# A change to a kernel

A Trainium2 kernel in Tile. Each change is traced through the code before it is run; then its result is given, and at the end why.

## The inputs

From the reference program:

~~~python
D_MODEL = 1024
BATCH = 1
SEQ = 512
DEPTH = 1
DEC_BATCH = 1
DEC_SEQ = 512
PAST_LEN = 128
A_HEADS = 8
A_KV_HEADS = 2
A_HEAD_DIM = 64
WINDOW = 128
BLOCK = 128
B_HEADS = 8
Q_LORA = 256
KV_LORA = 128
QK_NOPE = 64
QK_ROPE = 32
V_HEAD = 64
D_FF = 2816
CONV_W = 3
ROPE_THETA = 10000.0
EPS = 1e-6
NEG_INF = -1e30
A_Q = A_HEADS * A_HEAD_DIM
A_KV = A_KV_HEADS * A_HEAD_DIM
B_QK = QK_NOPE + QK_ROPE
IN_SPLITS = (A_Q, A_Q + A_KV, A_Q + 2 * A_KV, A_Q + 2 * A_KV + Q_LORA, A_Q + 2 * A_KV + Q_LORA + KV_LORA, A_Q + 2 * A_KV + Q_LORA + KV_LORA + QK_ROPE, A_Q + 2 * A_KV + Q_LORA + KV_LORA + QK_ROPE + D_MODEL)
IN_TOTAL = A_Q + 2 * A_KV + Q_LORA + KV_LORA + QK_ROPE + 2 * D_MODEL
kernel_name = 'hybrid_swa_mla_convffn_adaln_encoder'
_drawn_inputs = setup_inputs
def setup_inputs(seed: int = 0) -> dict:
    key = jax.random.key(seed)
    ks = jax.random.split(key, 32)
    f32 = jnp.float32
    def nrm(k, shape, fan_in):
        return jax.random.normal(k, shape, f32) * (fan_in ** -0.5)
    def gain(k, shape):
        return 1.0 + 0.1 * jax.random.normal(k, shape, f32)
    def small(k, shape, scale):
        return scale * jax.random.normal(k, shape, f32)
    L = DEPTH
    return {
        'x_prompt': jax.random.normal(ks[0], (BATCH, SEQ, D_MODEL), f32),
        'x_sample': jax.random.normal(ks[1], (DEC_BATCH, DEC_SEQ, D_MODEL), f32),
        'c_prompt': jax.random.normal(ks[2], (BATCH, D_MODEL), f32),
        'c_sample': jax.random.normal(ks[3], (DEC_BATCH, D_MODEL), f32),
        'w_ada': nrm(ks[4], (L, D_MODEL, 6 * D_MODEL), D_MODEL),
        'b_ada': small(ks[5], (L, 6 * D_MODEL), 0.02),
        'g_attn': gain(ks[6], (L, D_MODEL)),
        'w_in': nrm(ks[7], (L, D_MODEL, IN_TOTAL), D_MODEL),
        'gq_a': gain(ks[8], (L, A_HEAD_DIM)),
        'gk_a': gain(ks[9], (L, A_HEAD_DIM)),
        'sink_a': small(ks[10], (L, A_HEADS), 0.5),
        'g_cq': gain(ks[11], (L, Q_LORA)),
        'w_uq': nrm(ks[12], (L, Q_LORA, B_HEADS * B_QK), Q_LORA),
        'g_ckv': gain(ks[13], (L, KV_LORA)),
        'w_ukv': nrm(ks[14], (L, KV_LORA, B_HEADS * (QK_NOPE + V_HEAD)), KV_LORA),
        'gq_b': gain(ks[15], (L, B_QK)),
        'gk_b': gain(ks[16], (L, B_QK)),
        'w_o_a': nrm(ks[17], (L, A_Q, D_MODEL), A_Q),
        'w_o_b': nrm(ks[18], (L, B_HEADS * V_HEAD, D_MODEL), B_HEADS * V_HEAD),
        'w_out': nrm(ks[19], (L, D_MODEL, D_MODEL), D_MODEL),
        'g_ffn': gain(ks[20], (L, D_MODEL)),
        'w_up': nrm(ks[21], (L, D_MODEL, 2 * D_FF), D_MODEL),
        'conv_w': nrm(ks[22], (L, CONV_W, 2 * D_FF), CONV_W),
        'conv_b': small(ks[23], (L, 2 * D_FF), 0.02),
        'w_down': nrm(ks[24], (L, D_FF, D_MODEL), D_FF),
    }
def setup_inputs(seed=0):
    import zlib
    import numpy as np
    out = dict(_drawn_inputs(seed))
    spreads = {}
    factors = {'g_attn': 3.547,
     'gq_a': 8.0,
     'gk_a': 8.0,
     'sink_a': 8.0,
     'g_cq': 8.0,
     'g_ckv': 3.028,
     'gq_b': 8.0,
     'gk_b': 8.0,
     'conv_b': 4.791}
    for name, (base, spread) in spreads.items():
        noise = np.random.default_rng([zlib.crc32(name.encode()), seed]).standard_normal(out[name].shape)
        drawn = base * np.exp(spread * noise) if base else spread * noise
        out[name] = __import__('jax').numpy.asarray(drawn.astype(out[name].dtype))
    for name, factor in factors.items():
        out[name] = (out[name] * factor).astype(out[name].dtype)
    return out
~~~

## The kernel

This version passes the check below. Parts that the changes do not touch are left out, as marked.

~~~python
from contextlib import ExitStack
import concourse.bass as bass
import concourse.tile as tile
from concourse import mybir
from concourse.masks import make_identity
from concourse._compat import with_exitstack
F32 = mybir.dt.float32
F32R = mybir.dt.float32r
BF16 = mybir.dt.bfloat16
AF = mybir.ActivationFunctionType
ALU = mybir.AluOpType
AX = mybir.AxisListType
PSUM = bass.MemoryType.PSUM
DRAM = bass.MemoryType.DRAM
D = 1024
NB = 2
S = 512
TOK = NB * S
NT = S // 128
KD = D // 128
AH, AKV, AD = 8, 2, 64
QL, KVL = 256, 128
BH, NOPE, ROPE, VH = 8, 64, 32, 64
BQK = NOPE + ROPE
ZA = AH * AD + 2 * AKV * AD
ZB = QL + KVL + ROPE
ZW = ZA + ZB
ZC = ((0, ZB), (ZB, 384), (ZB + 384, 384))
PW = 2 * (BQK + BQK + VH)
GW = 4 * AD + 2 * AD
FF = 2816
NP = FF // 128
EPS = 1e-6
BIG = -1e30
@with_exitstack
def encoder_block(ctx, tc, x, c_t, w_ada0, b_col, w_ada, b_ada, cols, w_z, w_g, gains, tabs, sink,
                  w_uq, w_ukv, w_o, w_out, w_up, conv, w_down, out):
    nc = tc.nc
    V, A, G, PE, SY = nc.vector, nc.scalar, nc.gpsimd, nc.tensor, nc.sync
    const = ctx.enter_context(tc.tile_pool(name="const", bufs=1))
    dram = ctx.enter_context(tc.tile_pool(name="dram", bufs=1, space=DRAM))
    qa_d = dram.tile([TOK, AKV, GW], F32, name="qa_d")
    qb_d = dram.tile([TOK, BH // 2, PW], F32, name="qb_d")
    gate_d = dram.tile([NB, KD, 128, 2, S], F32, name="gate_d")
    o_d = dram.tile([NB, 8, 128, S], F32, name="o_d")
    g_d = dram.tile([NB, NP, 128, S], F32, name="g_d")
    x1_d = dram.tile([TOK, D], F32, name="x1_d")
    gt_d = dram.tile([2, NB, D], F32, name="gt_d")
    ident = const.tile([128, 128], F32, name="ident")
    make_identity(nc, ident)
    colt = const.tile([128, 16], F32, name="colt")
    SY.dma_start(colt, cols)
    mod = const.tile([128, 48, NB], F32, name="mod")
    a1 = const.tile([128, KD, NB], F32, name="a1")
    a2 = const.tile([128, KD, NB], F32, name="a2")
    gcol = const.tile([128, 2], F32, name="gcol")
    V.memset(gcol, 1.0)
    SY.dma_start(gcol[0:NOPE, 0:1], gains[2 * AD:2 * AD + NOPE].unsqueeze(1))
    SY.dma_start(gcol[0:NOPE, 1:2], gains[2 * AD + BQK:2 * AD + BQK + NOPE].unsqueeze(1))
    def split_pool(hi, lo, raw):
        G.tensor_scalar(out=hi, in0=raw, scalar1=1.0, scalar2=0.0, op0=ALU.mult, op1=ALU.add)
        G.tensor_sub(lo, raw, hi.bitcast(F32))
    def split_fast(hi, lo, raw):
        A.copy(hi, raw)
        V.tensor_sub(lo, raw, hi.bitcast(F32))
    def mm3(ps, lh, ll, rh, rl, first, last):
        PE.matmul(ps, lhsT=lh, rhs=rh, start=first, stop=False)
        PE.matmul(ps, lhsT=lh, rhs=rl, start=False, stop=False)
        PE.matmul(ps, lhsT=ll, rhs=rh, start=False, stop=last)
    def rsqrt(pool, a, width):
        y = pool.tile([128, 16], F32, name="rsq_y", bufs=2)[:, :width]
        u = pool.tile([128, 16], F32, name="rsq_u", bufs=2)[:, :width]
        A.activation(y, a, AF.Sqrt)
        V.reciprocal(y, y)
        V.tensor_mul(u, a, y)
        V.tensor_mul(u, u, y)
        V.tensor_scalar(out=u, in0=u, scalar1=-0.5, scalar2=1.5, op0=ALU.mult, op1=ALU.add)
        V.tensor_mul(a, y, u)
    def mean_eps(a, ss, n):
        V.tensor_scalar(out=a, in0=ss, scalar1=1.0 / n, scalar2=EPS, op0=ALU.mult, op1=ALU.add)
    def bcast(ap, dim, shape):
        return ap.unsqueeze(dim).broadcast_to(shape)
    def modulated(pool, pst, xts, b, a, sh, h_hi, h_lo, k):
        ps = pst.tile([128, S], F32, name="pst")
        for j in range(NT):
            PE.transpose(ps[:, j * 128:(j + 1) * 128], xts[j](k), ident)
        tmp = pool.tile([128, S], F32, name="tmp", bufs=2)
        A.activation(tmp, ps, AF.Identity, scale=a[:, k, b:b + 1], bias=mod[:, sh + k, b:b + 1])
        V.tensor_copy(h_hi[:, k, :], tmp)
        V.tensor_sub(h_lo[:, k, :], tmp, h_hi[:, k, :].bitcast(F32))
    hp = ctx.enter_context(tc.tile_pool(name="hp", bufs=4))
    def hblk(name, shape=None, dt=F32R):
        return hp.tile(shape or [128, KD, S], dt, name=name, tag="h")
# ... lines 94 to 97 left out
    with ExitStack() as st:
        zp = st.enter_context(tc.tile_pool(name="zp", bufs=1))
        psz = st.enter_context(tc.tile_pool(name="psz", bufs=2, space=PSUM))
        psa = st.enter_context(tc.tile_pool(name="psa", bufs=1, space=PSUM))
        c_in = zp.tile([128, KD, NB], F32, name="c_in")
        SY.dma_start(c_in, c_t)
        c_s = zp.tile([128, KD, 32], F32, name="c_s")
        G.memset(c_s, 0.0)
        A.activation(c_s[:, :, 0:NB], c_in, AF.Silu)
        bcol = zp.tile([128, 2 * KD], F32, name="bcol")
        SY.dma_start(bcol, b_col)
        def ada():
            for part in range(2):
                br = zp.tile([128, 512], F32, name="br")
                SY.dma_start(br, b_ada[part])
                ps = psa.tile([128, 512], F32, name="psa")
                for k in range(KD):
                    w = zp.tile([128, KD, 4, 64], F32, name="w_ada", bufs=3).rearrange("p a b c -> p (a b c)")
                    SY.dma_start(w, w_ada[part, k])
                    for j in range(4):
                        PE.matmul(ps[32 * j:32 * j + 32, :], lhsT=c_s[:, k, :], rhs=w[:, 512 * j:512 * (j + 1)],
                                  start=k == 0, stop=k == KD - 1)
                    yield
                row = br
                V.tensor_add(row, ps, br)
                pt = psa.tile([128, 512], F32, name="psa")
# ... lines 124 to 132 left out
            for b in range(NB):
                V.scalar_tensor_tensor(out=a2[:, :, b], in0=mod[:, 32:32 + KD, b], scalar=1.0,
                                       in1=colt[:, KD:2 * KD], op0=ALU.add, op1=ALU.mult)
        def table(tc_, ts_, off, dim, g0):
            SY.dma_start(tc_, tabs[:, off:off + dim].rearrange("(i p) d -> p i d", p=128))
            SY.dma_start(ts_, tabs[:, off + dim:off + 2 * dim].rearrange("(i p) d -> p i d", p=128))
            g = zp.tile([128, dim], F32, name="g_tab", bufs=2)
            SY.dma_start(g, gains[g0:g0 + dim].partition_broadcast(128))
            h = dim // 2
            V.tensor_mul(tc_, tc_, bcast(g, 1, [128, NT, dim]))
            V.tensor_mul(ts_[:, :, 0:h], ts_[:, :, 0:h], bcast(g[:, h:dim], 1, [128, NT, h]))
            V.tensor_mul(ts_[:, :, h:dim], ts_[:, :, h:dim], bcast(g[:, 0:h], 1, [128, NT, h]))
        urs = st.enter_context(ExitStack())
        ur = urs.enter_context(tc.tile_pool(name="ur", bufs=1, side="right"))
        tcb = ur.tile([128, NT, 2, ROPE], F32, name="tcb")
        tsb = ur.tile([128, NT, 2, ROPE], F32, name="tsb")
        for m in range(2):
            table(tcb[:, :, m], tsb[:, :, m], 2 * AD, ROPE, 2 * AD + m * BQK + NOPE)
        tca = zp.tile([128, NT, 2, AD], F32, name="tca")
        tsa = zp.tile([128, NT, 2, AD], F32, name="tsa")
        for m in range(2):
            table(tca[:, :, m], tsa[:, :, m], 0, AD, (1 - m) * AD)
        gbc = ur.tile([128, QL + KVL], F32, name="gbc")
        SY.dma_start(gbc, gains[2 * AD + 2 * BQK:2 * AD + 2 * BQK + QL + KVL].partition_broadcast(128))
        uq = ur.tile([128, 2, 2, BH * BQK], F32R, name="uq")
        ukv = ur.tile([128, 2, BH * 128], F32R, name="ukv")
        def weights(c0, cw, k0=0, n=KD):
            tiles = []
            for k in range(k0, k0 + n, 2):
                raw = zp.tile([128, 2, ZB], F32, name="wz_raw", bufs=2)
                SY.dma_start(raw[:, :, :cw], w_z[:, k:k + 2, c0:c0 + cw])
                for j in range(2):
                    w = zp.tile([128, 2, ZB], F32R, name="wz", bufs=10)
                    split_pool(w[:, 0, :cw], w[:, 1, :cw], raw[:, j, :cw])
                    tiles.append(w)
            return tiles
        with ExitStack() as s0:
            wk = s0.enter_context(tc.tile_pool(name="t0", bufs=1, side="right"))
            pst = s0.enter_context(tc.tile_pool(name="pst", bufs=3, space=PSUM))
            pz2 = s0.enter_context(tc.tile_pool(name="pz2", bufs=2, space=PSUM))
            xn = [None] * (2 * NT)
            def norm(t):
                xt = wk.tile([128, D], F32, name="xt", bufs=2 * NT)
                SY.dma_start(xt, x[t * 128:(t + 1) * 128, :])
                ss = wk.tile([128, 2], F32, name="ss", bufs=4)
                for q in range(2):
                    junk = wk.tile([128, S], F32, name="tmp", bufs=2)
                    A.activation(junk, xt[:, q * S:(q + 1) * S], AF.Square, accum_out=ss[:, q:q + 1])
                r = wk.tile([128, 1], F32, name="r", bufs=4)
                V.tensor_add(r, ss[:, 0:1], ss[:, 1:2])
                mean_eps(r, r, D)
                rsqrt(wk, r, 1)
                V.tensor_scalar(out=xt, in0=xt, scalar1=r, scalar2=None, op0=ALU.mult)
                xn[t] = lambda k, xt=xt: xt[:, k * 128:(k + 1) * 128]
            for t in range(NT):
                norm(t)
            tiles = []
            acc = [(psz if t < 2 else pz2).tile([128, 512], F32, name="psz" if t < 2 else "pz2") for t in range(NT)]
            cw = ZC[0][1]
            for k in range(KD):
                w = zp.tile([128, KD, 4, 64], F32, name="w_ada", bufs=3)
# ... lines 194 to 198 left out
                ps = psa.tile([128, 64], F32, name="psa")
# ... lines 200 to 203 left out
                row = wk.tile([128, 64], F32, name="row0", bufs=2)
                V.tensor_copy(row, ps)
                pt = psa.tile([64, 128], F32, name="psa")
# ... lines 207 to 212 left out
                V.scalar_tensor_tensor(out=a1[:, k, :], in0=mod[:, KD + k, :], scalar=1.0,
                                       in1=colt[:, k:k + 1].broadcast_to([128, NB]), op0=ALU.add, op1=ALU.mult)
                modulated(wk, pst, xn[:NT], 0, a1, 0, h_hi[0], h_lo[0], k)
                for t in range(NT):
# ... lines 217 to 221 left out
            for k in range(4):
                rw = zp.tile([128, 2, ZB], F32, name="wz_raw", bufs=2).rearrange("p a n -> p (a n)")
# ... lines 224 to 231 left out
            for t in range(NT):
                zo = zp.tile([128, ZB], F32, name="zo", bufs=4)
                A.copy(zo[:, :cw], acc[t][:, :cw])
                zfirst.append(zo)
        with ExitStack() as s0:
            bst = s0.enter_context(ExitStack())
            wk = bst.enter_context(tc.tile_pool(name="prepb", bufs=1))
            ppr = bst.enter_context(tc.tile_pool(name="ppr", bufs=1, space=PSUM))
            ppq = bst.enter_context(tc.tile_pool(name="ppq", bufs=2, space=PSUM))
            def rope(eng, out_, src, tc_, ts_, shape, dim, nm, bufs=1):
                h = dim // 2
                ix = (slice(None),) * (len(shape) - 1)
                t1 = wk.tile(shape, F32, name=f"t1{nm}", tag="t1" if dim == AD else "t1" + nm, bufs=bufs)
                t2 = wk.tile(shape, F32, name=f"t2{nm}", tag="t2" if dim == AD else "t2" + nm, bufs=bufs)
                eng.tensor_mul(t1, src, tc_)
                eng.tensor_mul(t2[ix + (slice(0, h),)], src[ix + (slice(h, dim),)], ts_[ix + (slice(0, h),)])
                eng.tensor_mul(t2[ix + (slice(h, dim),)], src[ix + (slice(0, h),)], ts_[ix + (slice(h, dim),)])
                eng.tensor_add(out_, t1, t2)
            def z_tile(t, tiles, cw):
                b, i = divmod(t, NT)
                sl = slice(i * 128, (i + 1) * 128)
                ps = psz.tile([128, 512], F32, name="psz")
                for k in range(KD):
                    mm3(ps[:, :cw], h_hi[b][:, k, sl], h_lo[b][:, k, sl], tiles[k][:, 0, :cw], tiles[k][:, 1, :cw],
                        k == 0, k == KD - 1)
                zo = zp.tile([128, ZB], F32, name="zo", bufs=4)
                A.copy(zo[:, :cw], ps[:, :cw])
                return zo
            def prep_b(t, zt):
                i = t % NT
                ss = wk.tile([128, 3], F32, name="ssb", bufs=3)
                for j, (c0, c1) in enumerate(((0, QL), (QL, QL + KVL), (QL + KVL, ZB))):
                    jc = wk.tile([128, QL], F32, name="jc", tag="t1", bufs=1)
                    A.activation(jc[:, :c1 - c0], zt[:, c0:c1], AF.Square, accum_out=ss[:, j:j + 1])
                rc = wk.tile([128, 2], F32, name="rc", bufs=2)
# ... lines 267 to 269 left out
                cn = wk.tile([128, QL + KVL], F32, name="cn", bufs=2)
# ... lines 271 to 273 left out
                kr = wk.tile([128, ROPE], F32, name="kr", bufs=3)
                rope(G, kr, zt[:, QL + KVL:ZB], tcb[:, i, 1], tsb[:, i, 1], [128, ROPE], ROPE, "kr")
                pt = ppr.tile([128, 3, 128], F32, name="ppr")
                for j in range(3):
                    PE.transpose(pt[:, j, :], cn[:, j * 128:(j + 1) * 128], ident)
                ct = wk.tile([128, 2, 3, 128], F32R, name="ct", bufs=2)
                A.copy(ct[:, 0], pt)
                V.tensor_sub(ct[:, 1], pt, ct[:, 0].bitcast(F32))
                yield
                pq = ppq.tile([128, 2, 512], F32, name="ppq")
                HW_ = BH * BQK // 2
                for hf in range(2):
                    for k in range(2):
                        cs = slice(hf * HW_, (hf + 1) * HW_)
                        mm3(pq[:, hf, :HW_], ct[:, 0, k], ct[:, 1, k], uq[:, 0, k, cs], uq[:, 1, k, cs], k == 0, k == 1)
                pk = ppq.tile([128, 2, 512], F32, name="ppq")
                for hf in range(2):
                    cs = slice(hf * 512, (hf + 1) * 512)
                    mm3(pk[:, hf], ct[:, 0, 2], ct[:, 1, 2], ukv[:, 0, cs], ukv[:, 1, cs], True, True)
                qf = wk.tile([128, BH, BQK], F32, name="qf", bufs=2)
                kf = wk.tile([128, BH, BQK], F32, name="kf", bufs=2)
                vf = wk.tile([128, BH, VH], F32, name="vf", bufs=2)
# ... lines 296 to 300 left out
                sb = wk.tile([128, 2, BH], F32, name="sb", bufs=2)
                sq = wk.tile([128, BH, BQK], F32, name="sq", bufs=2)
                A.activation(sq, qf, AF.Square)
                V.reduce_sum(sb[:, 0], sq, axis=AX.X)
                sk_ = wk.tile([128, BH, BQK], F32, name="sq", bufs=2)[:, :, 0:NOPE]
                A.activation(sk_, kf[:, :, 0:NOPE], AF.Square)
                V.reduce_sum(sb[:, 1], sk_, axis=AX.X)
                V.tensor_scalar(out=sb[:, 1], in0=sb[:, 1], scalar1=ss[:, 2:3], scalar2=None, op0=ALU.add)
                sbf = sb.rearrange("p a h -> p (a h)")
                mean_eps(sbf, sbf, BQK)
                rsqrt(wk, sbf, 2 * BH)
                V.tensor_scalar(out=sb[:, 0], in0=sb[:, 0], scalar1=BQK ** -0.5, scalar2=None, op0=ALU.mult)
                shr = [128, BH, ROPE]
                qr = qf[:, :, NOPE:BQK]
# ... lines 315 to 321 left out
            def prep_a(t, zt, part):
                i = t % NT
                n = 6 if part else 4
                zh = zt[:, :n * AD].rearrange("p (h d) -> p h d", d=AD)
                sqv = wk.tile([128, 6, AD], F32, name="sq", bufs=2)[:, :n]
                A.activation(sqv, zh, AF.Square)
                rs = wk.tile([128, 6], F32, name="rs", bufs=2)
                V.reduce_sum(rs[:, :n], sqv, axis=AX.X)
                mean_eps(rs[:, :n], rs[:, :n], AD)
                rsqrt(wk, rs[:, :n], n)
                q0 = 0 if part else 2
                V.tensor_scalar(out=rs[:, q0:n], in0=rs[:, q0:n], scalar1=AD ** -0.5, scalar2=None, op0=ALU.mult)
                oa = wk.tile([128, 6, AD], F32, name="oa", bufs=2)
                if part:
                    sh = [128, 6, AD]
                    rope(V, oa, zh, bcast(tca[:, i, 1], 1, sh), bcast(tsa[:, i, 1], 1, sh), sh, AD, "a")
                else:
                    sh = [128, 2, 2, AD]
                    two = lambda a: a.rearrange("p (m h) d -> p m h d", m=2)
# ... lines 341 to 344 left out
                if part:
                    SY.dma_start(rows[:, 0, 2 * AD:4 * AD], fl(oa[:, 0:2]))
                    SY.dma_start(rows[:, 1, 0:4 * AD], fl(oa[:, 2:6]))
                else:
                    SY.dma_start(rows[:, 0, 0:2 * AD], fl(oa[:, 2:4]))
                    SY.dma_start(rows[:, :, 4 * AD:5 * AD], oa[:, 0:2])
                    SY.dma_start(rows[:, :, 5 * AD:6 * AD], zt[:, 4 * AD:6 * AD].rearrange("p (h d) -> p h d", d=AD))
            pend = None
            for t in range(2 * NT):
                it = prep_b(t, zfirst[t] if t < NT else z_tile(t, tiles, ZC[0][1]))
                next(it)
                for _ in pend or ():
# ... lines 357 to 362 left out
            wk = s0.enter_context(tc.tile_pool(name="prepa", bufs=1))
# ... lines 364 to 371 left out
    mp = ctx.enter_context(tc.tile_pool(name="mp", bufs=1))
    def mblk(name, tag, shape=None, dt=F32R):
        return mp.tile(shape or [128, KD, S], dt, name=name, tag=tag, bufs=2)
    with ExitStack() as st:
        gw = st.enter_context(tc.tile_pool(name="gw", bufs=1, side="right"))
        wk = st.enter_context(tc.tile_pool(name="wka", bufs=1))
        pps = st.enter_context(tc.tile_pool(name="pps", bufs=2, space=PSUM))
        ppt = st.enter_context(tc.tile_pool(name="ppt", bufs=2, space=PSUM))
        ppo = st.enter_context(tc.tile_pool(name="ppo", bufs=2, space=PSUM))
        psg = st.enter_context(tc.tile_pool(name="psg", bufs=2, space=PSUM))
        def gates():
            def load(f):
                w = gw.tile([128, 2, 2, KD, 128], F32R, name=f"wg{f % 2}")
                for m in range(2):
                    raw = gw.tile([128, KD, 128], F32, name="wg_raw", bufs=2)
                    SY.dma_start(raw, w_g[f, :, m])
                    for k in range(0, KD, 4):
                        split_pool(w[:, 0, m, k:k + 4], w[:, 1, m, k:k + 4], raw[:, k:k + 4])
                return w
            w_next = load(0)
            for f in range(KD):
                w = w_next
                for q in range(4):
# ... lines 395 to 397 left out
                    ps = psg.tile([128, S], F32, name="psg")
                    for k in range(KD):
                        for n, (wl, hl) in enumerate(((0, h_hi), (0, h_lo), (1, h_hi))):
                            PE.matmul(ps, lhsT=w[:, wl, m, k, :], rhs=hl[b][:, k, :],
                                      start=k == 0 and n == 0, stop=k == KD - 1 and n == 2)
                            yield
                    go = gw.tile([128, S], F32, name="go", bufs=2)
                    A.copy(go, ps)
                    SY.dma_start(gate_d[b, f, :, m], go)
        def softmax(ps, n, plen):
            nm = wk.tile([128, 1], F32, name="nm", bufs=6)
            V.tensor_reduce(nm, ps[:, :n], op=ALU.max, axis=AX.X, negate=True)
            p = wk.tile([128, 513], F32, name="p", bufs=4)
            l = wk.tile([128, 1], F32, name="l", bufs=6)
            A.activation(p[:, :n], ps[:, :n], AF.Exp, bias=nm, accum_out=l)
            V.reciprocal(l, l)
            G.tensor_scalar(out=p[:, :plen], in0=p[:, :plen], scalar1=l, scalar2=1.0, op0=ALU.mult, op1=ALU.mult)
            return p
        def transposed(p, plen, dst_hi, dst_lo):
            pt = ppt.tile([128, 512], F32, name="ppt")
            for j in range(plen // 128):
                PE.transpose(pt[:, j * 128:(j + 1) * 128], p[:, j * 128:(j + 1) * 128], ident)
            ptv = pt[:, :plen].rearrange("p (j q) -> p j q", q=128)
            A.copy(dst_hi, ptv)
            V.tensor_sub(dst_lo, ptv, dst_hi.bitcast(F32))
        def gather_out(po, o, r):
            s = wk.tile([128, S], F32, name="osum", bufs=1)
            A.copy(s[r:r + 64, :], po[64:128, :])
            V.tensor_add(o[r:r + 64, :], po[0:64, :], s[r:r + 64, :])
        def evac(ps, rows, col, hi, lo):
            A.activation(hi, ps, AF.Identity, scale=gcol[0:rows, col:col + 1])
            V.scalar_tensor_tensor(out=lo, in0=ps, scalar=gcol[0:rows, col:col + 1], in1=hi.bitcast(F32),
                                   op0=ALU.mult, op1=ALU.subtract)
        class PairB:
            units = [(h, i) for h in range(2) for i in range(NT)]
            prep_from = 2
            def __init__(self, b, g):
                self.b, self.g, self.p = b, g, {}
            def prep(self):
                ld = wk.tile([128, NT, PW], F32, name="ldb", tag="ld", bufs=1)
                SY.dma_start(ld, qb_d[self.b * S:(self.b + 1) * S, self.g].rearrange("(i p) n -> p i n", p=128))
                self.vs = wk.tile([128, NT, 2, 2, VH], F32R, name="vsb", tag="s4", bufs=2)
                vv = ld[:, :, 4 * BQK:PW].rearrange("p i (h d) -> p i h d", h=2)
                A.copy(self.vs[:, :, :, 0, :], vv)
                V.tensor_sub(self.vs[:, :, :, 1, :], vv, self.vs[:, :, :, 0, :].bitcast(F32))
                self.qk = mblk("qk", "st", [128, 2, 4, S])
                for h in range(2):
                    for m in range(2):
                        pt = ppt.tile([128, 512], F32, name="ppt")
                        c0 = (2 * m + h) * BQK
                        for i in range(NT):
                            PE.transpose(pt[0:BQK, i * 128:(i + 1) * 128], ld[:, i, c0:c0 + BQK], ident)
                        evac(pt[0:BQK, :], BQK, m, self.qk[0:BQK, h, 2 * m, :], self.qk[0:BQK, h, 2 * m + 1, :])
                        yield
            def scores(self, u):
                h, i = u
                sl = slice(i * 128, (i + 1) * 128)
                q = self.qk[0:BQK, h]
                ps = pps.tile([128, 512], F32, name="pps")
                mm3(ps, q[:, 0, sl], q[:, 1, sl], q[:, 2, :], q[:, 3, :], True, True)
                return softmax(ps, S, S)
            def spread(self, u, pn):
                h, i = u
                if i == 0:
                    self.p[h] = mblk("p", "pt", [128, 2, NT, S])
                sl = slice(i * 128, (i + 1) * 128)
                transposed(pn, S, self.p[h][:, 0, :, sl], self.p[h][:, 1, :, sl])
                return h if i == NT - 1 else None
            def values(self, h):
                po = ppo.tile([128, S], F32, name="ppo")
                for j in range(NT):
                    for m in range(2):
                        PE.matmul(po, lhsT=self.vs[:, j, h].rearrange("p d e -> p (d e)"), rhs=self.p[h][:, m, j, :],
                                  start=j == 0 and m == 0, stop=j == NT - 1 and m == 1)
                if h == 0:
                    self.o = wk.tile([128, S], F32, name="o", bufs=2)
                gather_out(po, self.o, 64 * h)
                if h:
                    SY.dma_start(o_d[self.b, 4 + self.g], self.o)
        mask = wk.tile([128, 2, 128], F32, name="mask")
        G.memset(mask, 0.0)
        for j in range(2):
            n = 1 - 2 * j
            G.affine_select(out=mask[:, j], in_=mask[:, j], compare_op=ALU.is_ge, fill=BIG, base=0,
                            pattern=[[n, 128]], channel_multiplier=-n)
        sk = wk.tile([128, AH], F32, name="sk")
        SY.dma_start(sk, sink.partition_broadcast(128))
        HG = AH // AKV
        class GroupA:
            units = [(h, i) for h in range(HG) for i in range(NT)]
            prep_from = 5
            def __init__(self, b, g):
                self.b, self.g, self.p = b, g, {}
            def prep(self):
                ld = wk.tile([128, NT, GW], F32, name="lda", tag="ld", bufs=1)
                SY.dma_start(ld, qa_d[self.b * S:(self.b + 1) * S, self.g].rearrange("(i p) n -> p i n", p=128))
                ldh = ld.rearrange("p i (h d) -> p i h d", d=AD)
                blk = mblk("sta", "st", [128, 8 * S])
                self.qs = blk[:, 0:4 * S].rearrange("p (h n) -> p h n", h=HG)
                self.ks = blk[:, 4 * S:6 * S].rearrange("p (h n) -> p h n", h=2)
                self.vs = blk[:, 6 * S:7 * S].rearrange("p (i m d) -> p i m d", i=NT, m=2)
                kr, vz = ldh[:, :, HG, :], ldh[:, :, HG + 1, :]
                A.copy(self.vs[:, :, 0, :], vz)
                V.tensor_sub(self.vs[:, :, 1, :], vz, self.vs[:, :, 0, :].bitcast(F32))
                k2 = wk.tile([128, NT, 2, 2, AD], F32R, name="k2", tag="s4", bufs=2)
                for d in range(2):
                    A.copy(k2[:, :, 0, d, :], kr)
                for d in range(2):
                    V.tensor_sub(k2[:, :, 1, d, :], kr, k2[:, :, 0, 0, :].bitcast(F32))
                yield
                def stack(src, dst):
                    pt = ppt.tile([128, 512], F32, name="ppt")
                    for i in range(NT):
                        PE.transpose(pt[:, i * 128:(i + 1) * 128], src[:, i].rearrange("p d e -> p (d e)").bitcast(F32), ident)
                    A.copy(dst, pt)
                for w in range(2):
                    stack(k2[:, :, w], self.ks[:, w, :])
                yield
                for h0 in range(0, HG, 2):
                    q2 = wk.tile([128, NT, 2, 2, AD], F32R, name="q2", tag="s4", bufs=2)
                    A.copy(q2[:, :, :, 0, :], ldh[:, :, h0:h0 + 2, :])
                    V.tensor_sub(q2[:, :, :, 1, :], ldh[:, :, h0:h0 + 2, :], q2[:, :, :, 0, :].bitcast(F32))
                    yield
                    for h in range(2):
                        stack(q2[:, :, h], self.qs[:, h0 + h, :])
                        yield
            def scores(self, u):
                h, i = u
                k0, k1 = max(i - 1, 0), min(i + 2, NT)
                n = (k1 - k0) * 128
                ps = pps.tile([128, 512], F32, name="pps")
                ql = self.qs[:, h, i * 128:(i + 1) * 128]
                for m in range(2):
                    PE.matmul(ps[:, :n], lhsT=ql, rhs=self.ks[:, m, k0 * 128:k1 * 128], start=m == 0, stop=m == 1)
                m0, m1 = int(i == 0), int(i < NT - 1)
                edge = ps[:, :n].rearrange("p (j k) -> p j k", k=128)[:, 0 if i > 0 else 1:k1 - k0:2, :]
                V.tensor_add(edge, edge, mask[:, m0:m1 + 1, :])
                V.tensor_copy(ps[:, n:n + 1], sk[:, self.g * HG + h:self.g * HG + h + 1])
                return softmax(ps, n + 1, n)
            def spread(self, u, pn):
                h, i = u
                if i == 0:
                    self.p[h] = mblk("pa", "pt", [128, 2, NT, 3, 128])
                k0, k1 = max(i - 1, 0), min(i + 2, NT)
                f = [self.p[h][:, m].rearrange("p j s q -> p (j s) q") for m in range(2)]
                c0, c1 = k0 * 3 + i - k0 + 1, (k1 - 1) * 3 + i - k1 + 2
                transposed(pn, (k1 - k0) * 128, f[0][:, c0:c1 + 1:2, :], f[1][:, c0:c1 + 1:2, :])
                return h if i == NT - 1 else None
            def values(self, h):
                po = ppo.tile([128, S], F32, name="ppo")
                c = 0
                for j in (0, 3, 1, 2):
                    i0, i1 = max(j - 1, 0), min(j + 2, NT)
                    for m in range(2):
                        PE.matmul(po[:, i0 * 128:i1 * 128], lhsT=self.vs[:, j].rearrange("p m d -> p (m d)"),
# ... lines 553 to 555 left out
                if h % 2 == 0:
                    self.o = wk.tile([128, S], F32, name="o", bufs=2)
                gather_out(po, self.o, 64 * (h % 2))
                if h % 2:
                    SY.dma_start(o_d[self.b, (self.g * HG + h) // 2], self.o)
        blocks = [PairB(b, g) for b in range(NB) for g in range(BH // 2)] + [GroupA(b, g) for b in range(NB) for g in range(AKV)]
        gate = gates()
        def fill(n):
            for _ in range(n):
                next(gate, None)
        for _ in blocks[0].prep():
            fill(8)
        LAG = 3
        scored, heads = [], []
        nxt = iter(())
        todo = [(blk, u, n == 0) for blk in blocks for n, u in enumerate(blk.units)]
        for n in range(len(todo) + LAG + 2):
            if n < len(todo):
                blk, u, first = todo[n]
                if first:
                    for _ in nxt:
                        pass
                    bi, since = blocks.index(blk), 0
                    nxt = blocks[bi + 1].prep() if bi + 1 < len(blocks) else iter(())
                scored.append((blk, u, blk.scores(u)))
            fill(5)
            for blk_, h in heads:
                blk_.values(h)
            heads = []
            if scored and (n >= LAG):
                blk_, u_, p_ = scored.pop(0)
                h = blk_.spread(u_, p_)
                if h is not None:
                    heads.append((blk_, h))
            if n < len(todo):
                if since >= blk.prep_from:
                    next(nxt, None)
                since += 1
        for _ in gate:
            pass
    wp = ctx.enter_context(tc.tile_pool(name="wp", bufs=1, side="right"))
    pm = ctx.enter_context(tc.tile_pool(name="pm", bufs=8, space=PSUM))
    def bank(name):
        return pm.tile([128, 512], F32, name=name, tag="bank")
    def wraw(src):
        r = wp.tile([128, 512], F32, name="wraw", bufs=6)
        SY.dma_start(r, src)
        return r
    def wtile():
        return wp.tile([128, 2, 512], F32R, name="wt", bufs=8)
    HD = D // 2
    def w_half(hf):
        ws = []
        for k in range(KD):
            raw = wraw(w_out[k * 128:(k + 1) * 128, hf * HD:(hf + 1) * HD])
            w = wtile()
            (split_fast if hf else split_pool)(w[:, 0], w[:, 1], raw)
            ws.append(w)
        return ws
    m_hi, m_lo = [], []
    with ExitStack() as s0:
        wk = s0.enter_context(tc.tile_pool(name="wko", bufs=2))
        ob = []
        raws = [mblk("o_raw0", "st", dt=F32), hblk("o_raw1", dt=F32)]
        for b in range(NB):
            SY.dma_start(raws[b], o_d[b].rearrange("q p n -> p q n"))
            o = [mblk(f"o{b}{q}", "st" if b else "pt") for q in range(2)]
            for q in range(8):
                split_fast(o[0][:, q, :], o[1][:, q, :], raws[b][:, q, :])
            ob.append(o)
        for b in range(NB):
            m_hi.append(hblk(f"m_hi{b}"))
            m_lo.append(hblk(f"m_lo{b}"))
        def w_branch(f):
            raw = wk.tile([128, 2, 4, 128], F32, name="wo_raw", bufs=1)
            w = wk.tile([128, 2, 2, 4, 128], F32R, name="wo")
            SY.dma_start(raw, w_o[f])
            for m in range(2):
                split_pool(w[:, 0, m], w[:, 1, m], raw[:, m])
            return w
        def branches(f, b, w):
            gt = wk.tile([128, 2, S], F32, name="gt", bufs=2)
            SY.dma_start(gt, gate_d[b, f])
            A.activation(gt, gt, AF.Sigmoid)
            for m in range(2):
                ps = bank("psy")
                for k in range(4):
                    mm3(ps, w[:, 0, m, k, :], w[:, 1, m, k, :], ob[b][0][:, 4 * m + k, :], ob[b][1][:, 4 * m + k, :],
                        k == 0, k == 3)
                V.tensor_mul(gt[:, m, :], ps, gt[:, m, :])
            V.tensor_add(gt[:, 0, :], gt[:, 0, :], gt[:, 1, :])
            split_fast(m_hi[b][:, f, :], m_lo[b][:, f, :], gt[:, 0, :])
        for f in range(0, KD, 2):
            wo = [w_branch(f), w_branch(f + 1)]
            for b in range(NB):
                for q in range(2):
                    branches(f + q, b, wo[q])
    HB = {}
    def hop(name, i):
        return HB[name][:, :, i, :]
    with ExitStack() as s0:
        wk = s0.enter_context(tc.tile_pool(name="wkx", bufs=1))
        def tmp(tag):
            return wk.tile([128, S], F32, name=f"tmp_{tag}", bufs={"cc": 6, "sf": 4}.get(tag, 2))
        x1 = [mblk("x1_0", "st", [128, NT, D], F32), mblk("x1_1", "pt", [128, NT, D], F32)]
        ss = wk.tile([128, 2 * NT, 2], F32, name="ss2")
        def modulated_block(b, k, i0, n, dst):
            ps = bank("pst")[:, :n * 128]
            for j in range(n):
                PE.transpose(ps[:, j * 128:(j + 1) * 128], x1[b][:, i0 + j, k * 128:(k + 1) * 128], ident)
            A.activation(dst, ps, AF.Identity, scale=a2[:, k, b:b + 1], bias=mod[:, 24 + k, b:b + 1])
        def put(name, i, sl, src):
            split_fast(hop(name, i)[:, 0, sl], hop(name, i)[:, 1, sl], src)
        def project(b, i, hf, gtb):
            t = b * NT + i
            cs = slice(hf * HD, (hf + 1) * HD)
            sl = slice(i * 128, (i + 1) * 128)
            xv = x1[b][:, i, cs]
            SY.dma_start(xv, x[t * 128:(t + 1) * 128, cs])
            ps = bank("psx")
            for k in range(KD):
                mm3(ps, m_hi[b][:, k, sl], m_lo[b][:, k, sl], ws[k][:, 0], ws[k][:, 1], k == 0, k == KD - 1)
            y = tmp("u1")
            V.tensor_mul(y, ps, gtb)
            xo = y if hf else xv
            V.tensor_add(xo, y, xv)
            SY.dma_start(x1_d[t * 128:(t + 1) * 128, cs], xo)
            A.activation(tmp("u1"), xo, AF.Square, accum_out=ss[:, t, hf:hf + 1])
            if hf:
                r = wk.tile([128, 1], F32, name="r2", bufs=4)
                V.tensor_add(r, ss[:, t, 0:1], ss[:, t, 1:2])
                mean_eps(r, r, D)
                rsqrt(wk, r, 1)
                V.tensor_scalar(out=x1[b][:, i, 0:HD], in0=x1[b][:, i, 0:HD], scalar1=r, scalar2=None, op0=ALU.mult)
                V.tensor_scalar(out=xv, in0=xo, scalar1=r, scalar2=None, op0=ALU.mult)
        sh4 = [128, 2, 4, S]
        t4f = []
        def project_half(hf, order, between):
            for b in order:
                gtb = tmp("u0")
                SY.dma_start(gtb, gt_d[0, b, hf * HD:(hf + 1) * HD].partition_broadcast(128))
                for i in range(NT):
                    project(b, i, hf, gtb)
                    between(b, i)
        def second_sequence(q0, q1):
            for q in range(q0, q1):
                e = HB["e"][:, :, q, :]
                for m in range(2):
                    modulated_block(1, 4 * m + q, 0, NT, e[:, m])
                t3 = tmp("cc")
                V.tensor_sub(t3, e[:, 1], e[:, 0])
                put("e2", q, slice(0, S), e[:, 1])
                put("t3", q, slice(0, S), t3)
        def first_sequence(i):
            sl = slice(i * 128, (i + 2) * 128)
            for q in range(4):
                h = tmp("cc").rearrange("p (m n) -> p m n", m=2)
                e = HB["e"][:, :, q, sl]
                for m in range(2):
                    modulated_block(0, 4 * m + q, i, 2, h[:, m])
                    put("h2" if m else "h1", q, sl, h[:, m])
                V.tensor_sub(e[:, 0], e[:, 0], h[:, 0])
                V.tensor_sub(e[:, 1], e[:, 1], e[:, 0])
                V.tensor_sub(t4f[q][:, sl], h[:, 1], e[:, 1])
        def differences(q0, q1):
            for q in range(q0, q1):
                for nm, src in (("t2", HB["e"][:, 1, q, :]), ("t1", HB["e"][:, 0, q, :]), ("t4", t4f[q])):
                    put(nm, q, slice(0, S), src)
# ... lines 724 to 727 left out
                HB["e"] = mblk("e", "st", sh4, F32)
                HB["e2"], HB["t3"] = hblk("e2", sh4), hblk("t3", sh4)
                second_sequence(0, 2)
            elif i == 1:
                second_sequence(2, 4)
                HB["h1"], HB["h2"] = mblk("h1", "pt", sh4), mblk("h2", "pt", sh4)
                t4f.extend(tmp("sf") for _ in range(4))
            elif i == 2:
                first_sequence(0)
        ws = w_half(0)
        project_half(0, (0, 1), lambda b, i: None)
        ws = w_half(1)
        project_half(1, (1, 0), operands)
        cw = wk.tile([128, 2 * NP, 4], F32, name="cw")
        SY.dma_start(cw, conv)
        def split_w(raw, lo_eng):
            w = wtile()
            A.copy(w[:, 0], raw)
            lo_eng.tensor_sub(w[:, 1], raw, w[:, 0].bitcast(F32))
            return w.rearrange("p a (k n) -> p a k n", k=4)
        def weights_first(c):
            for q in range(2):
                yield split_w(wraw(w_up[c, 0, q]), G)
        def weights_rest(c, raws=None):
            a1, a2 = raws or (wraw(w_up[c, 0, 0]), wraw(w_up[c, 0, 1]))
# ... lines 753 to 755 left out
            G.tensor_sub(sf[1], sf[0], a1)
            yield split_w(sf[1], V)
            yield split_w(sf[0], V)
            G.tensor_sub(sf[2], a1, g1)
            yield split_w(sf[2], V)
            G.tensor_sub(sf[3], a2, sf[1])
            yield split_w(sf[3], V)
            yield split_w(g2, G)
        def weights_all(c):
            raws = (wraw(w_up[c, 0, 0]), wraw(w_up[c, 0, 1]))
            for r in raws:
                yield split_w(r, G)
            yield from weights_rest(c, raws)
        def product(ps, w, name, add=False, sl=slice(0, S)):
            for i in range(4):
                h = hop(name, i)
                for n, (wl, hl) in enumerate(((0, 0), (0, 1), (1, 0))):
                    PE.matmul(ps[:, sl], lhsT=w[:, wl, i], rhs=h[:, hl, sl], start=not add and i == 0 and n == 0,
                              stop=i == 3 and n == 2, skip_group_check=add)
        def copied(ps):
            c = tmp("cc")
            A.copy(c, ps)
            return c
        def conv1(c, m, src):
            cc = c + m * NP
            u = tmp(f"u{m}")
            A.activation(u, src, AF.Identity, scale=cw[:, cc, 1:2], bias=cw[:, cc, 3:4])
            V.scalar_tensor_tensor(out=u[:, 1:S], in0=src[:, 0:S - 1], scalar=cw[:, cc, 0:1], in1=u[:, 1:S],
                                   op0=ALU.mult, op1=ALU.add)
            V.scalar_tensor_tensor(out=u[:, 0:S - 1], in0=src[:, 1:S], scalar=cw[:, cc, 2:3], in1=u[:, 0:S - 1],
                                   op0=ALU.mult, op1=ALU.add)
            return u
        def gated(c, b, ua, ug):
            A.activation(ug, ug, AF.Silu)
            V.tensor_mul(ua, ua, ug)
            SY.dma_start(g_d[b, c], ua)
        def first_products(w, banks, sl=slice(0, S)):
            for i, name in enumerate(("h1", "h2")):
                product(banks[i], w[i], name, sl.start > 0, sl)
        def first_value(banks):
            p1 = copied(banks[0])
            V.tensor_add(p1, p1, banks[1])
            return banks[0], p1
        def first(w):
            w, banks = [next(w), next(w)], (bank("px"), bank("pz"))
            first_products(w, banks)
            return first_value(banks)
        def rest(c, w, px, val0):
            product(px, next(w), "t2", True)
            u2 = copied(px)
            py = bank("py")
            product(py, next(w), "t1")
            p5 = copied(py)
            product(px, next(w), "t3", True)
            u3 = copied(px)
            ua = conv1(c, 0, val0)
            product(py, next(w), "e2", True)
            V.tensor_add(p5, p5, u3)
            V.tensor_add(u2, u2, py)
            product(px, next(w), "t4", True)
            gated(c, 0, ua, conv1(c, 1, px))
            gated(c, 1, conv1(c, 0, u2), conv1(c, 1, p5))
        EARLY, HALVES = 4, 2
# ... lines 819 to 832 left out
        for c in range(NP):
            if c < EARLY:
                rest(c, weights_rest(c), *started[c])
            else:
                w = weights_all(c)
                rest(c, w, *first(w))
    with ExitStack() as s0:
        wk = s0.enter_context(tc.tile_pool(name="wke", bufs=2))
        slots = ("pt", "h", "st", "h")
        n = 0
        LATE = 3
        for b in range(NB):
            gt = wk.tile([128, D], F32, name="gtf")
# ... lines 846 to 848 left out
            def products(i, k0, k1):
                for k in range(k0, k1):
                    w, g = steps[k]
                    for hf in range(2):
                        cs = slice(hf * 512, (hf + 1) * 512)
                        sl = slice(i * 128, (i + 1) * 128)
                        mm3(pss[i][hf], g[:, 0, sl], g[:, 1, sl], w[:, 0, cs], w[:, 1, cs], k == 0, k == NP - 1)
            for k in range(NP):
                tag = slots[n % 4]
                n += 1
                blk = hblk("wd", [128, 8 * S]) if tag == "h" else mblk("wd", tag, [128, 8 * S])
                w = blk[:, 0:4 * S].rearrange("p (a n) -> p a n", a=2)
                g = blk[:, 4 * S:6 * S].rearrange("p (a n) -> p a n", a=2)
                split_fast(g[:, 0], g[:, 1], wraw(g_d[b, k]))
                for hf in range(2):
                    cs = slice(hf * 512, (hf + 1) * 512)
                    (split_pool if hf else split_fast)(w[:, 0, cs], w[:, 1, cs], wraw(w_down[k * 128:(k + 1) * 128, cs]))
                steps.append((w, g))
                if k < NP - LATE:
                    for i in range(NT):
                        products(i, k, k + 1)
            for i in range(NT):
                t = b * NT + i
                products(i, NP - LATE, NP)
                xt = wk.tile([128, D], F32, name="xe", bufs=3)
                SY.dma_start(xt, x1_d[t * 128:(t + 1) * 128, :])
                for hf in range(2):
                    cs = slice(hf * 512, (hf + 1) * 512)
                    y = wk.tile([128, 512], F32, name="ye", bufs=2)
                    V.tensor_mul(y, pss[i][hf], gt[:, cs])
                    V.tensor_add(xt[:, cs], xt[:, cs], y)
                SY.dma_start(out[t * 128:(t + 1) * 128, :], xt)
# ... lines 881 to 903 left out
    def rope(dim):
        inv = np.float32(1.0) / (np.float32(10000.0) ** (np.arange(0, dim, 2, dtype=np.float32) / np.float32(dim)))
        ang = np.arange(S, dtype=np.float32)[:, None] * inv[None, :].astype(np.float32)
        co, si = np.cos(ang).astype(np.float32), np.sin(ang).astype(np.float32)
        return [co, co, -si, si]
# ... lines 909 to 912 left out
    w_o = np.stack([f("w_o_a"), f("w_o_b")], 0)
# ... lines 914 to 921 left out
def kernel(**inputs):
# ... lines 923 to 928 left out
    for name, a in _layout(inputs).items():
        arrays[f"in_{name}_dram"] = a
        args.append(nc.dram_tensor(f"in_{name}_dram", a.shape, _mybir.dt.from_np(a.dtype), kind="ExternalInput").ap())
    args.append(nc.dram_tensor("out_0_dram", (TOK, D), F32, kind="ExternalOutput").ap())
# ... lines 933 to 938 left out
~~~

## The check

Each version is built for the chip and then run in the instruction-level simulator with its race detector on. The run must end, and the outputs must be finite and agree with the reference within bounds. A version can fail by a data race, a semaphore race, a deadlock, NaN or inf, wrong values, a read of memory that it has not written, or a refusal by the build. The simulator fills memory that was never written with NaN and refuses most reads of bytes that still belong to an earlier tile. Tile gives a tile its slot at its first write; tiles of one tag take their slots in the order in which the code first writes them, while other ready work may be reordered; a deadlock over slots is found when the kernel is built. The race detector takes semaphore waits and drains, with what follows from them, as order. Queue order serves between TensorE's matmuls and transposes, except in the row-tile case below; on another engine it does not order a compute instruction's write after an earlier compute instruction's read, whatever the distance. It also counts as data races, when nothing orders them, two engines on one PSUM bank and 32-partition quadrant, reads included; two matmuls from different row tiles of one tiling mode into one bank and quadrant; and two Pool instructions in which different Q7 cores both read or both write the same 16 partitions, the cores being counted from each operand's start partition. A wait on an engine's compute instruction covers its earlier compute instructions. Most reads of SBUF or PSUM bytes last written under another tensor's name are refused, padding included.

## Change 1, to the kernel above

~~~diff
--- before.py
+++ after.py
@@ -57,8 +57,10 @@
     V.memset(gcol, 1.0)
     SY.dma_start(gcol[0:NOPE, 0:1], gains[2 * AD:2 * AD + NOPE].unsqueeze(1))
     SY.dma_start(gcol[0:NOPE, 1:2], gains[2 * AD + BQK:2 * AD + BQK + NOPE].unsqueeze(1))
-    def split_pool(hi, lo, raw):
-        G.tensor_scalar(out=hi, in0=raw, scalar1=1.0, scalar2=0.0, op0=ALU.mult, op1=ALU.add)
+    def split_pool(hi, lo, raw, in_order=False):
+        ins = G.tensor_scalar(out=hi, in0=raw, scalar1=1.0, scalar2=0.0, op0=ALU.mult, op1=ALU.add)
+        if in_order:
+            tc.keep_in_program_order(ins)
         G.tensor_sub(lo, raw, hi.bitcast(F32))
     def split_fast(hi, lo, raw):
         A.copy(hi, raw)
@@ -428,14 +430,17 @@
             A.activation(hi, ps, AF.Identity, scale=gcol[0:rows, col:col + 1])
             V.scalar_tensor_tensor(out=lo, in0=ps, scalar=gcol[0:rows, col:col + 1], in1=hi.bitcast(F32),
                                    op0=ALU.mult, op1=ALU.subtract)
+        WA, WB, FA, FB = 4, 2, 3, 1
         class PairB:
             units = [(h, i) for h in range(2) for i in range(NT)]
-            prep_from = 2
+            prep_from = FB
             def __init__(self, b, g):
                 self.b, self.g, self.p = b, g, {}
             def prep(self):
                 ld = wk.tile([128, NT, PW], F32, name="ldb", tag="ld", bufs=1)
                 SY.dma_start(ld, qb_d[self.b * S:(self.b + 1) * S, self.g].rearrange("(i p) n -> p i n", p=128))
+                for _ in range(WB):
+                    yield
                 self.vs = wk.tile([128, NT, 2, 2, VH], F32R, name="vsb", tag="s4", bufs=2)
                 vv = ld[:, :, 4 * BQK:PW].rearrange("p i (h d) -> p i h d", h=2)
                 A.copy(self.vs[:, :, :, 0, :], vv)
@@ -485,12 +490,14 @@
         HG = AH // AKV
         class GroupA:
             units = [(h, i) for h in range(HG) for i in range(NT)]
-            prep_from = 5
+            prep_from = FA
             def __init__(self, b, g):
                 self.b, self.g, self.p = b, g, {}
             def prep(self):
                 ld = wk.tile([128, NT, GW], F32, name="lda", tag="ld", bufs=1)
                 SY.dma_start(ld, qa_d[self.b * S:(self.b + 1) * S, self.g].rearrange("(i p) n -> p i n", p=128))
+                for _ in range(WA):
+                    yield
                 ldh = ld.rearrange("p i (h d) -> p i h d", d=AD)
                 blk = mblk("sta", "st", [128, 8 * S])
                 self.qs = blk[:, 0:4 * S].rearrange("p (h n) -> p h n", h=HG)
@@ -609,7 +616,10 @@
         for k in range(KD):
             raw = wraw(w_out[k * 128:(k + 1) * 128, hf * HD:(hf + 1) * HD])
             w = wtile()
-            (split_fast if hf else split_pool)(w[:, 0], w[:, 1], raw)
+            if hf:
+                split_fast(w[:, 0], w[:, 1], raw)
+            else:
+                split_pool(w[:, 0], w[:, 1], raw, in_order=True)
             ws.append(w)
         return ws
     m_hi, m_lo = [], []
@@ -627,11 +637,11 @@
             m_hi.append(hblk(f"m_hi{b}"))
             m_lo.append(hblk(f"m_lo{b}"))
         def w_branch(f):
-            raw = wk.tile([128, 2, 4, 128], F32, name="wo_raw", bufs=1)
             w = wk.tile([128, 2, 2, 4, 128], F32R, name="wo")
-            SY.dma_start(raw, w_o[f])
             for m in range(2):
-                split_pool(w[:, 0, m], w[:, 1, m], raw[:, m])
+                raw = wk.tile([128, 4, 128], F32, name="wo_raw", bufs=3)
+                SY.dma_start(raw, w_o[f, :, m])
+                split_pool(w[:, 0, m], w[:, 1, m], raw)
             return w
         def branches(f, b, w):
             gt = wk.tile([128, 2, S], F32, name="gt", bufs=2)
@@ -650,6 +660,8 @@
             for b in range(NB):
                 for q in range(2):
                     branches(f + q, b, wo[q])
+            if f == 4:
+                ws = w_half(0)
     HB = {}
     def hop(name, i):
         return HB[name][:, :, i, :]
@@ -734,7 +746,6 @@
                 t4f.extend(tmp("sf") for _ in range(4))
             elif i == 2:
                 first_sequence(0)
-        ws = w_half(0)
         project_half(0, (0, 1), lambda b, i: None)
         ws = w_half(1)
         project_half(1, (1, 0), operands)
~~~

### Trace

1. The hunks, in order.
 - `split_pool` gains `in_order=False`; when true, the result of the `hi` instruction goes to `tc.keep_in_program_order(ins)`.
 - `WA, WB, FA, FB = 4, 2, 3, 1`; `PairB.prep_from` goes 2 to 1, and two bare yields follow its `ldb` DMA (tag `ld`, bufs 1), ahead of `vs` (tag `s4`) and `qk` (tag `st`).
 - `GroupA.prep_from` goes 5 to 3, and four bare yields follow its `lda` DMA, ahead of `sta`, `k2`, `q2`.
 - `w_half`: half 0 calls `split_pool(..., in_order=True)`.
 - `w_branch`: `wo_raw` becomes [128, 4, 128] with 3 buffers, one DMA per `m` from `w_o[f, :, m]`.
 - `w_half(0)` moves from before `project_half(0, ...)` to after the branches of `f == 4`; tags `wraw` (6) and `wt` (8).

2. Names. The class bodies read `FB` and `FA`, and the generators read `WB` and `WA`. All four are locals of the enclosing function, assigned on the line before `class PairB`. Legal Python, bound in time.

3. Prep counts after a PairB. Such a block has 8 units, and `since` runs 0 to 7, so `next(nxt)` runs at 1..7, seven calls. A PairB prep now yields 2 + 4 = 6 times: call 1 issues the load, call 2 only yields, call 3 writes `vs`, `qk` and the first transposes, calls 4 to 6 do the other three, call 7 ends. Anything left is drained by `for _ in nxt: pass` before the next block's first `scores`. Hence `self.qk` and `self.vs` exist before use.

4. Prep counts around GroupA. Its prep yields 4 + 1 + 1 + 2 * 3 = 12 times. After the last PairB: call 1 loads, calls 2 to 4 pass, call 5 writes `sta` and `k2`, call 6 stacks them, call 7 writes the first `q2`; the drain does the rest. After a GroupA, 16 units give calls at `since` 3..15, thirteen, so the prep ends. The first block runs all its yields with `fill(8)`, 48 gate steps rather than 32, out of 8 * 4 * 24 = 768. `next(gate, None)` and the final `for _ in gate` accept any split.

5. Does the earlier load overwrite a live `ld`? The tag has one slot. Block n+1's load is written during block n's units, but block n's prep was drained before its first unit, so every copy, subtract and transpose reading the old `ld` precedes it in the code. The release depends on those accessors, and the DMA waits for it. No reader lies after the new writer, so neither a stale read nor a cycle comes of it.

6. Can `s4` (2 slots) and `ppt` (2 banks) lock each other? Consider the last pairs B6, B7, then A0. B7's `vs` lives until `values(1)` of B7, three or four units into A0. `k2` needs B6's `vs` released. B6's unit 7 is spread at B7's n-offset 2 and its values are issued at offset 3; `k2` is now written at `since` 5, later in the code than both. The first `q2` needs a slot while B7's `vs` is still held: `k2` frees its own after the four `stack` reads of call 6, so slots come from the free pool there. The second `q2` takes the first one's slot after two stacks. The `ppt` tiles of those stacks precede B7's last spreads in the code, but none of them waits for B7's values. No cycle.
 PairB to PairB: `vs` is written at `since` 3, where `heads` runs before `next(nxt)`, so the values of the block two back have been issued already.

7. `st` (2 slots): at `since` 3 or 5 the block before the current one has issued all its `scores`, the only readers of its `qk` or `sta`. The current block holds one slot and the new tile gets the other.

8. `w_branch` shapes. The old DMA filled [128, 2, 4, 128] from `w_o[f]`, so `w_o[f, :, m]` is [128, 4, 128], equal to the new `raw`. `w[:, 0, m]` and `w[:, 1, m]` are [128, 4, 128] as well. Each raw is wholly written under its own name before the two Pool reads. Both Pool instructions use SBUF only; the Trainium skill's ban on GpSimd in PSUM is not touched. Their operands all start at partition 0, so each Q7 core keeps to its own 16 partitions, and the `tensor_sub` reading `hi` reads what the same core wrote. Four raws per pair through 3 slots: the fourth waits for the first's split, which is earlier.

9. Space while `wko` is open, in bytes per partition. hp 4 * 16384 = 65536; mp 4 * 16384 = 65536; wp 6 * 2048 + 8 * 4096 = 45056; wko: wo 2 * 8192 = 16384, gt 2 * 4096 = 8192, wo_raw 3 * 2048 = 6144 (4096 before), 30720 in all; const 512 + 64 + 384 + 64 + 64 + 8 = 1096, slightly more with padding. Total 207944. The Trainium skill's SBUF page gives 224 KiB less 16 KiB scratch, 212992. About 5 KB stays free.

10. The moved `ws = w_half(0)`. `range(0, KD, 2)` gives 0, 2, 4, 6, so `f == 4` is met exactly once. The `ws` bound there is the function-level name that `project` reads; `w_half`'s own `ws` is local to it. `wp` was opened before this block and outlives `s0`, so the tiles remain allocated for `project_half(0)`.
 Slots: 8 `wt` tiles, all first users of the tag, and 8 `wraw` over 6 slots; raws 6 and 7 wait for splits 0 and 1. Nothing in branches 6 and 7 takes `wraw` or `wt`. `w_half(1)` afterwards needs `wt` tiles released by the matmuls of `project_half(0)`, which precede it in the code.

11. Does pinning these Pool instructions to program order close a loop? Pool work ahead of them is the splits of f = 0..5. Those wait on `wo` slots, freed by branches 0..3, and on their raw loads, all earlier in the code. The pinned `hi` writes wait for `wraw` loads, and the loads of raws 6 and 7 for earlier splits and their subtracts. The splits of f = 6, 7 come behind and wait for branches 4 and 5, already issued. Every wait points backwards, so program order is executable. The call changes no data and removes no wait. How the builder implements it is not printed; the instruction it takes is the builder call's return value.

12. Do values change? `split_pool` does the same arithmetic as before for half 0, the branch weights are the same elements, and the gate matmuls keep their own order within each `psg` tile. `start` and `stop` flags are unaltered, and PSUM banks still come from separate tiles.

13. Weighing. Nothing followed leads to a fault. The riskiest new access is the early `wt` and `wraw` writing inside the branch loop under the in-order pin; eight fresh `wt` slots and backward-only waits close it. Next is A0's `q2` while B7's `vs` is held, closed by `k2` freeing its slot. What remains open is the unprinted behaviour of the ordering call. The forecast is a pass.

Verdict before the run: it passes the check (chance of passing: 88 in 100).

### Result

The version passed the check.

## Why change 1 passed

A near version deadlocked:

~~~text
DeadlockException: Deadlock detected!
Tile lda_5144 (needed by I-5145, InstDMACopy from kernel.py::493) is waiting for a slot of tag 'ld' of pool 'wka' (bufs=1); all of that tag's slots are held by lda_4741.
Tile k2_4746 (needed by I-4747, InstTensorCopy from kernel.py::504) is waiting for a slot of tag 's4' of pool 'wka' (bufs=2); all of that tag's slots are held by vsb_4272, vsb_4522.
Tile p_4818 (needed by I-4820, InstActivation from kernel.py::412) is waiting for a slot of tag 'p' (without tag= or offset=, a tile's tag is its name) of pool 'wka' (bufs=4); all of that tag's slots are held by p_4670, p_4707, p_4757, p_4792.
[cut]
~~~

From that version to this one (the hunks that bear on the fault; 7 others are left out):

~~~diff
--- before.py
+++ after.py
@@ -429,7 +431,8 @@
             V.scalar_tensor_tensor(out=lo, in0=ps, scalar=gcol[0:rows, col:col + 1], in1=hi.bitcast(F32),
                                    op0=ALU.mult, op1=ALU.subtract)
+        WA, WB, FA, FB = 4, 2, 3, 1
         class PairB:
             units = [(h, i) for h in range(2) for i in range(NT)]
-            prep_from = 2
+            prep_from = FB
             def __init__(self, b, g):
                 self.b, self.g, self.p = b, g, {}
@@ -492,4 +497,6 @@
                 ld = wk.tile([128, NT, GW], F32, name="lda", tag="ld", bufs=1)
                 SY.dma_start(ld, qa_d[self.b * S:(self.b + 1) * S, self.g].rearrange("(i p) n -> p i n", p=128))
+                for _ in range(WA):
+                    yield
                 ldh = ld.rearrange("p i (h d) -> p i h d", d=AD)
                 blk = mblk("sta", "st", [128, 8 * S])
@@ -578,5 +585,4 @@
                     bi, since = blocks.index(blk), 0
                     nxt = blocks[bi + 1].prep() if bi + 1 < len(blocks) else iter(())
-                    prep_from = blk.prep_from if blk.__class__ is blocks[min(bi + 1, len(blocks) - 1)].__class__ else 0
                 scored.append((blk, u, blk.scores(u)))
             fill(5)
@@ -590,5 +596,5 @@
                     heads.append((blk_, h))
             if n < len(todo):
-                if since >= prep_from:
+                if since >= blk.prep_from:
                     next(nxt, None)
                 since += 1
~~~

The place most open to breaking is the last PairB (B7 below), while A0's prep runs: `k2` needs one of two `s4` slots, and the slot of the previous pair (B6) is freed only by `values(1)`.

With `LAG = 3`, B6's last unit is spread at B7's offset 2, and its values are issued at offset 3. Here `FB` = 1 and `WA` = 4 put A0's load at `since` 1 and `k2` at `since` 5, after both. The two `stack` calls follow at `since` 6.

The near version had `prep_from = ... else 0` where the next block's class differs, and no waiting yields. `k2` came at offset 0 and the two stacks at offset 1, first in line for the two `ppt` banks, in code order ahead of B6's last spread. That spread waits behind the stacks, the stacks for `k2`, `k2` for B6's slot, and the slot for values that need the spread.

The message names `k2_4746` waiting on `vsb_4272, vsb_4522`, likely B6 and B7. `p_4818` and `lda_5144` are likely consequences; the `ppt` link comes from the code, as the printed part does not name it. The rule is the check's: tiles of one tag are first written in code order. The earlier passing kernel was protected by `prep_from = 2`: `k2` at offset 2, after that spread, and stacks at offset 3, after the values.

On a chip. No chip run of this version is shown, and a pass in the simulator leaves that open.

The trace in hindsight. The forecast was right, and step 6 decided it: `k2` at `since` 5 lies behind B6's spread at offset 2 and values at offset 3. Step 7 has one gap and one false claim. "at `since` 3 or 5" leaves out GroupA to GroupA, where `FA` = 3 and `WA` = 4 put `sta` at `since` 7. "the only readers of its `qk` or `sta`" is wrong for `sta`: `self.vs` is a slice of `blk`, and GroupA's `values` reads it. The slot is still safe, since those values are issued at offset 3 of the next block. Step 6 miscounts "the four `stack` reads of call 6": `for w in range(2)` makes two `stack` calls of four transposes each, eight reads of `k2`; the slot is freed after them all the same. Step 11's doubt about `tc.keep_in_program_order`, an unprinted builder call, is settled for this build by the pass.

To carry over. When a change moves the start of a prefetch in a lagged pipeline, work out for each kind of block transition the offset at which the old holder's last reader is issued, and check that no tile of a shared tag, such as the `ppt` banks, is queued ahead of that reader while waiting for its slot.
